# A change to a kernel

A Trainium2 kernel in raw Bass. Each change is traced through the code before it is run; then its result is given, and at the end why.

## The inputs

From the reference program:

~~~python
D_MODEL = 1024
BATCH = 1
SEQ = 512
DEPTH = 1
CONV_W = D_MODEL // 2
N_HEADS = 8
HEAD_DIM = (D_MODEL - CONV_W) // N_HEADS
ATTN_W = N_HEADS * HEAD_DIM
IN_COLS = 3 * CONV_W + 3 * ATTN_W
CONV_K = 3
D_FF = 2816
PLE_DIM = 256
DILATED_PAIRS = ((128, 1), (512, 4), (2048, 16))
BLOCK = 128
EPS = 1e-6
MIX_WIDTH = D_MODEL
A_HEADS = 4
A_DV = MIX_WIDTH // 2 // A_HEADS
A_DK = A_DV // 2
B_HEADS = 4
B_DV = MIX_WIDTH // 2 // B_HEADS
B_DK = B_DV // 2
A_QK = A_HEADS * A_DK
A_V = A_HEADS * A_DV
B_QK = B_HEADS * B_DK
B_V = B_HEADS * B_DV
GLA_RANK = 16
GLA_GATE_TEMP = 16.0
CONV_W_2 = 3
CHUNK = 64
IN_WIDTHS = (2 * A_QK, A_V, A_V, 4 * A_HEADS, B_QK, B_QK, B_V, B_V, 2 * GLA_RANK)
IN_COLS_2 = 2 * A_QK + A_V + A_V + 4 * A_HEADS + B_QK + B_QK + B_V + B_V + 2 * GLA_RANK
_drawn_inputs = setup_inputs
def setup_inputs(seed=0):
    out = dict(first_inputs(seed))
    for name, value in second_inputs(seed + 1).items():
        if name != "x":
            out[name + "_2"] = value
    return out
def setup_inputs(seed=0):
    import zlib
    import numpy as np
    out = dict(_drawn_inputs(seed))
    spreads = {}
    factors = {'conv_b': 7.12,
     'ffn_conv_b': 8.0,
     'g_ple': 6.096,
     'mlstm_conv_b_2': 4.954,
     'mlstm_norm_2': 3.201,
     'gla_b_2': 34.865,
     'ffn_conv_b_2': 6.084,
     'gla_norm_2': 5.644}
    for name, (base, spread) in spreads.items():
        noise = np.random.default_rng([zlib.crc32(name.encode()), seed]).standard_normal(out[name].shape)
        drawn = base * np.exp(spread * noise) if base else spread * noise
        out[name] = __import__('jax').numpy.asarray(drawn.astype(out[name].dtype))
    for name, factor in factors.items():
        out[name] = (out[name] * factor).astype(out[name].dtype)
    return out
~~~

## The kernel

This version passes the check below. Parts that the changes do not touch are left out, as marked.

~~~python
from contextlib import ExitStack
import concourse.bass as bass
from concourse import mybir
F32 = mybir.dt.float32
F32R = mybir.dt.float32r
ALU = mybir.AluOpType
ACT = mybir.ActivationFunctionType
P = 128
T = 512
NT = T // P
D = 1024
DK = D // P
# ... lines 13 to 17 left out
HD = 64
H2 = 4
# ... lines 20 to 23 left out
BIG = (256, 128)
SMALL = (64, 32, 16, 8, 4, 2, 1)
NL = len(BIG) + len(SMALL)
# ... lines 27 to 38 left out
class Stage:
    def __init__(self, sem, base):
        self.sem = sem
        self.base = base
# ... lines 43 to 64 left out
def tokens(j, n=1):
    return slice(j * P, (j + n) * P)
def build(nc, dram, out):
    ctx = ExitStack()
    with ctx:
        base = [(nc.sbuf_base + 63) // 64 * 64]
        def put(name, shape, dt, at=None):
            size = 4
            for s in shape[1:]:
                size *= s
            if at is None:
                at = base[0]
                base[0] += (size + 31) // 32 * 32
            return nc.alloc_sbuf_tensor_at(name, shape, dt, offset=at)
        KB = 1024
        X = put("X", [P, DK, T], F32)
        S_at = base[0]
        SH = put("SH", [P, FC, T], F32R)
        SL = put("SL", [P, FC, T], F32R)
        A_at = base[0]
        AH = put("AH", [P, DK, T], F32R)
        AL = put("AL", [P, DK, T], F32R)
        WL_at = base[0]
# ... lines 88 to 90 left out
        TMP_at = base[0]
        TMP = put("TMP", [P, 4, T], F32)
        PAD = put("PAD", [P, 2, T + 2], F32)
        ACC = put("ACC", [P, T], F32)
        SQ = put("SQ", [P, 2, T], F32)
        RS = put("RS", [P, T], F32)
        PRM = put("PRM", [P, NPRM], F32)
        CST = put("CST", [P, 3, P], F32)
# ... lines 99 to 106 stand in the diff
        YH = put("YH", [P, DK, T], F32R, S_at)
        YL = put("YL", [P, DK, T], F32R, S_at + 16 * KB)
        YC = put("YC", [P, CK, T], F32, S_at + 8 * KB)
        QT = put("QT", [P, CK, T], F32, S_at + 32 * KB)
        KT = put("KT", [P, CK, T], F32, S_at + 40 * KB)
        V = put("V", [P, NT, CW], F32, S_at + 48 * KB)
        BT = put("BT", [P, H1, T], F32, S_at + 56 * KB)
        YA = put("YA", [P, NT, CW], F32, S_at + 72 * KB)
        QH = put("QH", [P, CK, T], F32R, S_at + 24 * KB)
        QL = put("QL", [P, CK, T], F32R, S_at + 32 * KB)
        KH = put("KH", [P, CK, T], F32R, VA_at)
        KL = put("KL", [P, CK, T], F32R, S_at + 40 * KB)
        SC = put("SC", [P, 2, T], F32, S_at + 80 * KB)
        PT = put("PT", [P, 2, T], F32, S_at + 84 * KB)
        RQ = put("RQ", [P, 4, T], F32, S_at + 16 * KB)
        SCORES = (SC[:, 0, :], SC[:, 1, :], SEL[:, 0:T], SEL[:, T:2 * T])
        TURNED = (PT[:, 0, :], PT[:, 1, :], STK[:], PAD[:, 1, 2:T + 2])
# ... lines 124 to 131 left out
        PH = put("PH", [P, 2, T], F32R, TMP_at + 4 * KB)
        PL = put("PL", [P, 2, T], F32R, TMP_at)
        SG = put("SG", [P, DK, T], F32, S_at + 32 * KB)
        PP = put("PP", [P, DK, T], F32, S_at + 48 * KB)
        GH = put("GH", [P, DK, T], F32R, S_at)
        GL = put("GL", [P, DK, T], F32R, S_at + 16 * KB)
        R = S_at + 32 * KB
        VB = put("VB", [P, NT, CW], F32, R)
        YB = put("YB", [P, H2, T], F32, R + 8 * KB)
        AO = put("AO", [P, NT, CW], F32, R + 16 * KB)
        KQT = put("KQT", [P, 2, 2, T], F32, R + 24 * KB)
        XG = put("XG", [P, 2, T], F32, R + 32 * KB)
        SAB = put("SAB", [P, 2, 2, T], F32, R + 32 * KB)
        LVB = put("LVB", [P, 2, 2, T], F32, R + 40 * KB)
        STB = put("STB", [P, 2, T], F32, R + 44 * KB)
        LM = put("LM", [P, 7 * HD], F32, R + 48 * KB)
        AK = put("AK", [P, 2, T], F32, R + 52 * KB)
        LVS = put("LVS", [P, 7, 2, T], F32, A_at)
        AQ = put("AQ", [P, 2, T], F32, A_at + 28 * KB)
# ... lines 151 to 156 stand in the diff
        MIX2 = put("MIX2", [P, DK, T], F32, A_at)
        PS = ctx.enter_context(nc.psum_tensor("PS", [P, 8, T], F32))
        CUMP = PS[:, 2:4, :]
        pb = [PS[:, i, :] for i in range(8)]
        def sem(name):
            return ctx.enter_context(nc.semaphore(name))
        def prm(name, i=0, rows=slice(0, P)):
# ... lines 164 to 169 left out
        def ge(eng, s, v, more=0):
            if isinstance(s, Stage):
                s, more = s.sem, more + s.base
            eng.wait_ge(s, v + more)
        def wait(eng, s, i, per, v):
            if per * i + v > 0:
                ge(eng, s, per * i + v)
        CG = COL[:, 0:128].rearrange("p (t g r) -> p t g r", t=NT, g=4)
        BSS, MSS, DN, NRM = COL[:, 128:144], COL[:, 144:160], COL[:, 164:172], COL[:, 172:204]
        LOGS = (TMP[:, 0:2, :], AQ[:])
        MINS = (TMP[:, 2:4, :], AK[:])
        DIST = ((TMP[:, 2:4, :], AO[:, 0:2, :]), (TMP[:, 2:4, :], KQT[:, 0, :, :]))
        def near_sums(n):
            k = 2 * (n % 2)
            return TMP[:, k:k + 2, 7 * HD:8 * HD]
# ... lines 185 to 191 left out
        MROWS = (PAD[0:8, 1, 0:T], SQ[0:8, 0, :])
# ... lines 193 to 207 left out
        def stages(w, names, per, fewer=()):
            s, counts = sem(f"s_{w}"), [per - (n in fewer) for n in names]
            return {n: Stage(s, sum(counts[:i])) for i, n in enumerate(names)}
# ... lines 211 to 225 left out
        for w in ("pad", "t1", "ta", "t3", "act", "up", "h", "sh", "sl"):
            s_chunk = sem(f"s_ffn_{w}")
            FS["ffn"][w], FS["ffn2"][w] = Stage(s_chunk, 0), Stage(s_chunk, FC)
# ... lines 229 to 233 left out
        s_kqc, s_xgc = sem("s_kqc"), sem("s_xgc")
        s_brr, s_bsr, s_ym, s_yg = sem("s_brr"), sem("s_bsr"), sem("s_ym"), sem("s_yg")
        s_num = sem("s_num")
# ... lines 237 to 242 stand in the diff
        s_y2p = sem("s_y2p")
        STAB = (TMP[:, 2:4, :], STB)
        HSUM, HROOT = (2, 7, 7, 7), (3, 2, 7, 7, 7, 7, 7, 7)
        HTILE = tuple(RQ[:, e % 4, :] for e in range(6)) + (SQ[:, 0, :], SQ[:, 1, :])
# ... lines 247 to 253 left out
        (s_sel, s_row, s_rw8, s_gabs, s_stk, s_stt, s_cols, s_dup, s_msk, s_gpr, s_lax, s_xg, s_lm) = (
            sem(f"s_{w}") for w in ("sel", "row", "rw8", "gabs", "stk", "stt", "cols", "dup", "msk", "gpr", "lax",
                                      "xg", "lm"))
        s_vb, s_aof, s_dd, s_ee, s_lv, s_gs, s_gb, s_sad, s_sao, s_go, s_oc, s_ybq = (
            sem(f"s_{w}") for w in ("vb", "aof", "dd", "ee", "lv", "gs", "gb", "sad", "sao", "go", "oc", "ybq"))
        s_apad, s_a1, s_a3, s_aqk, s_br, s_va, s_zero = (
            sem(f"s_{w}") for w in ("apad", "a1", "a3", "aqk", "br", "va", "zero"))
        s_bc, s_ms2, s_ad, s_w, s_sw, s_mo, s_hb, s_hf, s_hst, s_gn, s_y2t, s_y2h, s_y2l = (
# ... lines 262 to 271 left out
        def _(sp):
            def load_x(k):
                sp.dma_start(X[:, k:k + 2, :], dram["x"][:, k:k + 2, :]).then_inc(s_xin[k // 2], 16)
            sp.dma_start(RAW[:, 0, :], dram["w"][0]).then_inc(s_raw[0], 16)
            load_x(0)
            sp.dma_start(PRM[:], dram["params"]).then_inc(s_prm, 16)
            for k in range(2, DK, 2):
                load_x(k)
            for u in range(1, NU):
# ... lines 281 to 283 left out
                sp.dma_start(RAW[:, slot, 0:width], dram["w"][u, :, 0:width]).then_inc(s_raw[slot], 16)
                if u == 1:
                    sp.dma_start(CST[:], dram["consts"]).then_inc(s_cst, 16)
                if u == NS:
                    sp.dma_start(BT[:], dram["bias"]).then_inc(s_bt, 16)
# ... lines 289 to 293 left out
        def _(pool):
            def split(u):
# ... lines 296 to 302 left out
                nc.gpsimd.tensor_tensor(WL[:, slot, 0:width], RAW[:, slot, 0:width],
                                        WH[:, slot, 0:width].bitcast(F32), ALU.subtract).then_inc(s_split, 1)
# ... lines 305 to 328 left out
            for m in range(H2):
                pool.wait_ge(s_y2h, m + 1)
                nc.gpsimd.tensor_tensor(YL[:, H2 + m, :], BR[:, m, :], YH[:, H2 + m, :].bitcast(F32),
                                        ALU.subtract).then_inc(s_y2p, 1)
# ... lines 333 to 338 left out
        def _(pe):
# ... lines 340 to 420 left out
            def head_sums(ht):
# ... lines 422 to 425 left out
                else:
                    pe.wait_ge(s_qk, 2 * ht)
# ... lines 428 to 477 left out
            def score_step(n):
                i, ht = NT - 1 - n % NT, n // NT
                w = (i + 1) * P
                if i == NT - 1:
                    pe.wait_ge(s_ql, 2 * ht + 2)
# ... lines 483 to 500 left out
            def value_step(n):
                i, ht = NT - 1 - n % NT, n // NT
# ... lines 503 to 685 left out
            def level_step(n):
                p, j = divmod(n, NT)
                if j == 0:
                    pe.wait_ge(s_lv, NL * (p + 1))
# ... lines 690 to 692 left out
                for m in range(7):
                    kq = level(3 + m) if m < 6 else KQT[:, p, :, :]
                    for u in range(2):
                        c = slice(j * P + u * HD, j * P + (u + 1) * HD)
                        for hh in range(2):
                            r = slice(hh * HD, (hh + 1) * HD)
                            ins = nc.tensor.matmul(PS[u * HD:(u + 1) * HD, hh, m * HD:(m + 1) * HD],
                                                   kq[r, 0, c], kq[r, 1, c], start=True, stop=True)
                ins.then_inc(s_gs, 1)
                if n:
                    pe.wait_ge(s_sao, n)
                for l, c in ((2, tokens(j)), (1, tokens(j ^ 1)), (0, slice(2 * P, T) if j < 2 else slice(0, 2 * P))):
                    kq = level(l)
                    for hh in range(2):
                        r = slice(hh * HD, (hh + 1) * HD)
                        ins = nc.tensor.matmul(PS[:, 2 + hh, c], kq[r, 0, tokens(j)], kq[r, 1, c],
                                               start=True, stop=True)
                ins.then_inc(s_gb, 1)
            def mix_step(n):
# ... lines 712 to 719 left out
                for hh in range(2):
                    h = 2 * p + hh
                    for i in range(NT):
                        ins = nc.tensor.matmul(PS[:, 6 + hh, tokens(i)], SAB[:, n % 2, hh, tokens(i)],
# ... lines 724 to 726 left out
            def turn_stack():
                pe.wait_ge(s_stk, 1)
                pe.wait_ge(s_stkd, 1)
                pe.wait_ge(s_oc, 1)
                for t in range(NT):
                    ins = nc.tensor.transpose(pb[6][:, tokens(t)], STK[:, tokens(t)], IDENT)
# ... lines 733 to 745 stand in the diff
                    ready(u)
                ks = range(4 * half, 4 * half + 4)
                ins = col_tiles(u, ks, ks, o, GH, GL, start=(half == 0), stop=(half == 1))
# ... lines 749 to 784 left out
            def state_bank(d, i):
                n = NT * d + i
                return PS[:, 4 + n // 3, (n % 3) * (DV + 1):(n % 3 + 1) * (DV + 1)]
            def lstm_scores(n):
# ... lines 789 to 800 stand in the diff
                    pe.wait_ge(s_oc, 2)
                    pe.wait_ge(s_brr, 2)
                for d in range(2):
                    pe.wait_ge(s_sw, 2 * n + d + 1)
# ... lines 805 to 807 left out
                    for i in tiles:
# ... lines 809 to 812 left out
                        ins = nc.tensor.matmul(state_bank(d, i), WT[:, n % 3, d, tokens(i)], VA[:, j, h, :],
# ... lines 814 to 827 left out
            def turn_output(n):
# ... lines 829 to 839 left out
                src = YB[:, n, :] if n < H2 else YM[:, n - H2, :]
# ... lines 841 to 886 left out
        def _(act):
            n_ac = [0]
            def link(ins):
                n_ac[0] += 1
                ins.then_inc(s_ac, 1)
                act.wait_ge(s_ac, n_ac[0])
            A = nc.scalar.activation
            def norm_tile(n, gain, i, per, j, hi, x=None, split=True):
                src = at(X, i, j, per) if x is None else x
                if split:
                    wait(act, s_x[n], i, per, j + 1)
                    A(at(hi, i, j, per), src, ACT.Copy, scale=prm_at(gain, 0, i, per, j)).then_inc(s_gh[n].sem, 1)
                wait(act, s_acc[n], i, per, j - 1)
                A(SQ[:, j % 2, :], src, ACT.Square).then_inc(s_sq[n].sem, 1)
            def root_of_columns(n):
                ge(act, s_ms[n], 1)
                A(RCOL, pb[6][:, 0:NT], ACT.Sqrt, bias=prm("eps", 3), scale=2.0 ** -20).then_inc(s_sd[n].sem, 1)
                ge(act, s_rs[n], 1)
                for t in range(2, NT):
                    A(DIAG[:, t, :], IDENT, ACT.Copy, scale=RCOL[:, t:t + 1]).then_inc(s_adiag[n].sem, 1)
            def norm_root(n, bank=6):
                ge(act, s_ms[n], 1)
                A(RS[:], pb[bank], ACT.Sqrt, bias=EPS_C).then_inc(s_sd[n].sem, 1)
            act.wait_ge(s_prm, 16)
            for k in range(DK):
                if k % 2 == 0:
                    act.wait_ge(s_xin[k // 2], 16)
                A(AH[:, k, :], X[:, k, :], ACT.Copy, scale=prm("g_mix", k)).then_inc(s_gh["mix"].sem, 1)
            for k in range(DK):
                if k >= 2:
                    ge(act, s_acc["mix"], k - 1)
                A(SQ[:, k % 2, :], X[:, k, :], ACT.Square).then_inc(s_sq["mix"].sem, 1)
            ge(act, s_ms["mix"], 1)
            A(RC, pb[2][:, 0:NT], ACT.Sqrt, bias=EPS_C).then_inc(s_rcd, 1)
            act.wait_ge(s_rsp, 1)
            A(RS[:], pb[3], ACT.Copy).then_inc(s_sd["mix"].sem, 1)
# ... lines 923 to 929 left out
            def column_roots(ht):
                if ht:
                    act.wait_ge(s_hsp, 2 * ht)
                for e in (2 * ht, 2 * ht + 1):
                    act.wait_ge(s_hms, 2 * ht + 2)
                    q, c = e % 2 == 0, slice(8 * (e % 2), 8 * (e % 2) + 8)
                    A(HCOL[:, c], pb[HSUM[ht]][:, c], ACT.Sqrt, bias=EPS64_C if q else EPS_C,
                      scale=1.0 if q else 1.0 / HD).then_inc(s_hsd, 1)
            def head_high(e):
                act.wait_ge(s_qk, e + 1)
                A((KH if e % 2 else QH)[:, e // 2, :], (KT if e % 2 else QT)[:, e // 2, :], ACT.Copy
                  ).then_inc(s_qh, 1)
# ... lines 942 to 948 left out
            for t in range(NT):
                A(V[:, t, :], pb[4 + t], ACT.Copy, scale=RC[:, t:t + 1]).then_inc(s_v, 1)
# ... lines 951 to 956 left out
            def conv_square(j):
# ... lines 958 to 962 left out
                A(SQ[:, j % 2, :], YC[:, j, :], ACT.Square).then_inc(s_ycsq, 1)
# ... lines 964 to 967 left out
            def conv_high(j):
                act.wait_ge(s_yn, j + 1)
                A(YH[:, j, :], CN[:, j % 2, :], ACT.Copy).then_inc(s_ynh, 1)
            def exponents(n):
                w = (NT - n % NT) * P
                for hh in range(2):
                    e, sc = 2 * n + hh, SCORES[2 * (n % 2) + hh][:, 0:w]
                    act.wait_ge(s_nm, e + 1)
                    A(sc, sc, ACT.Exp, bias=NM[:, e:e + 1], accum_out=DEN[:, e:e + 1]).then_inc(s_e, 1)
            def turned(n):
                w = (NT - n % NT) * P
                for hh in range(2):
# ... lines 980 to 982 left out
                    A(TURNED[2 * (n % 2) + hh][:, 0:w], pb[4 + hh][:, 0:w], ACT.Copy).then_inc(s_ptc, 1)
            for n in range(PAIRS + 1):
# ... lines 985 to 1009 left out
                if n == 9:
                    act.wait_ge(s_ycms, 1)
                    A(CCOL, CONV[:, 0:NT], ACT.Sqrt, bias=EPS_C, scale=float(D) / CW).then_inc(s_ycsd, 1)
# ... lines 1013 to 1042 left out
            for b in range(CK):
                A(YH[:, CK + b, :], pb[4 + b], ACT.Copy, scale=prm("g_oa", b)).then_inc(s_yh, 1)
# ... lines 1045 to 1047 left out
            for m in range(DK):
                ge(act, s_x["ffn"], m + 1)
                A(AH[:, m, :], X[:, m, :], ACT.Copy, scale=prm("g_ffn", m)).then_inc(s_gh["ffn"].sem, 1)
            for m in range(DK):
                if m >= 2:
                    ge(act, s_acc["ffn"], m - 1)
                A(SQ[:, m % 2, :], X[:, m, :], ACT.Square).then_inc(s_sq["ffn"].sem, 1)
            def ffn(f, norm, func, down):
                S = FS[f]
                norm_root(norm)
                def chunk(i, j):
# ... lines 1059 to 1065 left out
                    A(at(SH, i, j, 2), TMP[:, 2 + j, :], ACT.Copy).then_inc(S["sh"].sem, 1)
# ... lines 1067 to 1070 left out
                if f == "ffn":
                    ge(act, S["sl"], FC)
                    act.dma_start(PIN[:], dram["p"]).then_inc(s_pin, 16)
                    act.wait_ge(s_pin, 16)
                    for q in range(2):
                        A(PH[:, q, :], PIN[:, q, :], ACT.Copy).then_inc(s_ph, 1)
                def tile(i, j):
                    if f == "ffn":
                        norm_tile("ple", "g_ple", i, 2, j, AH)
                    else:
# ... lines 1081 to 1084 left out
                        A(at(MIX2, i, j, 2), pb[4 + j], ACT.Copy, scale=prm_at("fpost2", 0, i, 2, j)
# ... lines 1086 to 1089 left out
            for m in range(DK):
# ... lines 1091 to 1094 left out
                A(PP[:, m, :], pb[PBANK[m % 4]], ACT.Copy).then_inc(s_pp, 1)
                if m == 3:
                    norm_root("ple")
                    act.dma_start(SEL[64:96, 0:H2 * P], dram["gla_w"]).then_inc(s_sel, 16)
            for m in range(DK + 2):
                if m < DK:
                    act.wait_ge(s_pgt, m + 1)
                    A(SG[:, m, :], TMP[:, m % 2, :], ACT.Sigmoid).then_inc(s_sg, 1)
                if m >= 2:
                    norm_tile("mix2", "pre2", (m - 2) // 2, 2, m % 2, GH)
# ... lines 1105 to 1111 stand in the diff
                A(LOGS[g // 2][:, g % 2, :], pb[2 + g % 2], ACT.Abs, bias=prm("glab", g)).then_inc(s_gr, 1)
            def gate_exp(p):
                act.wait_ge(s_gr, 2 * (p + 1))
                A(LOGS[p], LOGS[p], ACT.Exp, scale=-1.0).then_inc(s_gx, 1)
            def gate_log(p):
                act.wait_ge(s_gx, p + 1)
                A(LOGS[p], LOGS[p], ACT.Ln, bias=ONE_C).then_inc(s_lax, 1)
            rows = slice(0, 8)
            act.wait_ge(s_row, 1)
            A(ROW[0], SQ[rows, 0, :], ACT.Identity, bias=prm("gib", 0, rows)).then_inc(s_gabs, 1)
            link(A(ROW[1], SQ[32:40, 0, :], ACT.Identity, bias=prm("gfb", 0, slice(32, 40))))
            link(A(ROW[2], ROW[1], ACT.Abs))
            link(A(ROW[2], ROW[2], ACT.Exp, scale=-1.0))
# ... lines 1125 to 1128 left out
            A(ROW[2], ROW[2], ACT.Ln, bias=ONE_C[rows]).then_inc(s_rw8, 1)
            def stack_row():
                act.wait_ge(s_gabs, 2)
                A(STK[32:40, :], ROW[1], ACT.Copy).then_inc(s_stk, 1)
            def gate_columns():
                act.wait_ge(s_stt, 1)
                link(A(CG, pb[6].rearrange("p (t g r) -> p t g r", t=NT, g=4)[:, :, :, 0:8], ACT.Copy))
                A(CG[:, :, 2:4, :], CG[:, :, 2:4, :], ACT.Exp, scale=-1.0).then_inc(s_cols, 1)
            def keys_copied(p):
                act.wait_ge(s_dup, 2 * (p + 1))
                A(KQT[:, p, :, :], PS[:, 0:2, :], ACT.Copy).then_inc(s_kqc, 1)
            def sums_copied(p):
                act.wait_ge(s_xg, 2 * (p + 1))
                A(CUMP, XG[:], ACT.Copy).then_inc(s_xgc, 1)
# ... lines 1143 to 1146 left out
            for t in range(NT):
                A(VB[:, t, :], pb[4 + t], ACT.Copy, scale=RC[:, t:t + 1]).then_inc(s_vb, 1)
# ... lines 1149 to 1154 left out
            def conv_first_tap(m):
                dst = (AQ if m < 2 else AK)[:, m % 2, :]
                act.wait_ge(s_apad, m + 1)
                A(dst, conv_source(m), ACT.Identity, bias=prm("mcb", m), scale=prm("mcw", 4 + m)).then_inc(s_a1, 1)
            def conv_gate(m):
                dst = (AQ if m < 2 else AK)[:, m % 2, :]
                act.wait_ge(s_a3, m + 1)
                A(dst, dst, ACT.Silu).then_inc(s_aqk, 1)
            def heads_out(p):
                act.wait_ge(s_go, NT * (p + 1))
                act.wait_ge(s_lv, NL * (p + 1))
                A(YB[:, 2 * p:2 * p + 2, :], PS[:, 6:8, :], ACT.Copy).then_inc(s_oc, 1)
            def far_copied(n):
# ... lines 1168 to 1170 left out
                A(SAB[:, n % 2, :, :], PS[:, 2:4, :], ACT.Copy).then_inc(s_sao, 1)
            def near_copied(n):
# ... lines 1173 to 1175 left out
                for u in range(2):
                    r = slice(u * HD, (u + 1) * HD)
                    ins = A(SAB[r, n % 2, :, j * P + u * HD:j * P + (u + 1) * HD], near_sums(n)[r], ACT.Copy)
                ins.then_inc(s_sad, 1)
            for l in range(NL):
                decay_step(0, l)
            act.wait_ge(s_used, UNITS["ao"][0] + 4)
            act.wait_ge(s_lv, NL)
# ... lines 1184 to 1199 left out
            for l in range(NL):
                decay_step(1, l)
                for m in taps.get(l, ()):
# ... lines 1203 to 1210 stand in the diff
                  scale=RC[:, t:t + 1]).then_inc(s_va, 1)
            for n in range(NT, 2 * NT):
                far_copied(n)
                near_copied(n)
            def high_gated(heads):
                for m in heads:
                    act.wait_ge(s_yg, m + 1)
                    A(YH[:, H2 + m, :], BR[:, m, :], ACT.Copy).then_inc(s_y2h, 1)
            def high_turned(heads):
                for m in heads:
                    act.wait_ge(s_y2t, H2 + m + 1)
                    A(YH[:, m, :], pb[TBANK[H2 + m]], ACT.Copy, scale=prm("mnorm", m)).then_inc(s_y2h, 1)
            def stabilisers_copied(h):
# ... lines 1224 to 1229 left out
                for d in range(2):
                    A(STAB[h % 2][:, d, :], pb[d], ACT.Copy).then_inc(s_bcc, 1)
            def scaled_states(h):
                act.wait_ge(s_hb, h + 1)
                for i in range(NT):
                    m = NT + i
                    ins = A(TMP[:, h % 2, tokens(i)], NUM[:, m, 0:DV], ACT.Copy, scale=DN[:, m:m + 1])
# ... lines 1237 to 1242 stand in the diff
                    if j == 0:
                        act.wait_ge(s_bcc, 2 * h + 2)
                    for d in range(2):
                        c = CG[:, j, d, h + H2 * d:h + H2 * d + 1]
                        act.wait_ge(s_ad, 2 * n + d + 1)
                        off = slice((j + 1) * P, T) if d == 0 else slice(0, j * P)
                        if off.stop > off.start:
                            A(WT[:, n % 3, d, off], STAB[h % 2][:, d, off], ACT.Exp, bias=c)
                        A(WT[:, n % 3, d, tokens(j)], WT[:, n % 3, d, tokens(j)], ACT.Exp).then_inc(s_w, 1)
                    if j == 2 and h < H2 - 1:
                        stabilisers_copied(h + 1)
                if n and n % NT == 0:
# ... lines 1255 to 1258 left out
                    for b, c in ((0, 3), (1, 3), (2, 2)):
                        A(NUM[:, 3 * b:3 * b + c, :].rearrange("p q c -> p (q c)"),
                          PS[:, 4 + b, 0:c * (DV + 1)], ACT.Copy).then_inc(s_num, 1)
                if n % NT == 2 and n > NT:
                    scaled_states(n // NT - 1)
                if n == 7:
                    act.wait_ge(s_ybq, 1)
                    A(BSS, BSS, ACT.Sqrt, bias=EPS_C, scale=1.0 / DV).then_inc(s_gn, 1)
# ... lines 1267 to 1273 left out
            A(MSS, MSS, ACT.Sqrt, bias=EPS_C, scale=1.0 / DV).then_inc(s_gn, 1)
            high_turned(range(0, H2))
            for m in range(DK):
                act.wait_ge(s_used, UNITS["wo2"][0] + m + 1)
                norm_tile("post", None, m // 2, 2, m % 2, None, x=pb[m % WB], split=False)
                A(MIX[:, m, :], pb[m % WB], ACT.Copy, scale=prm("post2", m)).then_inc(s_mix, 1)
# ... lines 1280 to 1287 left out
        def _(dve):
            V_ = nc.vector
            n_vc = [0]
            def link(ins):
                n_vc[0] += 1
                ins.then_inc(s_vc, 1)
                dve.wait_ge(s_vc, n_vc[0])
            def low(n, gain, i, per, j, hi, lo):
# ... lines 1296 to 1299 left out
            def add_square(n, i, per, j):
                wait(dve, s_sq[n], i, per, j + 1)
                if i == 0 and j == 0:
                    V_.tensor_copy(ACC[:], SQ[:, 0, :]).then_inc(s_acc[n].sem, 1)
                else:
                    wait(dve, s_acc[n], i, per, j)
                    V_.tensor_tensor(ACC[:], ACC[:], SQ[:, j % 2, :], ALU.add).then_inc(s_acc[n].sem, 1)
# ... lines 1307 to 1339 left out
            def spread_roots(ht):
                dve.wait_ge(s_hsd, 2 * ht + 2)
# ... lines 1342 to 1349 left out
            def head_low(e):
                dve.wait_ge(s_qh, e + 1)
                V_.tensor_tensor((KL if e % 2 else QL)[:, e // 2, :], (KT if e % 2 else QT)[:, e // 2, :],
                                 (KH if e % 2 else QH)[:, e // 2, :].bitcast(F32), ALU.subtract).then_inc(s_ql, 1)
# ... lines 1354 to 1377 left out
            def conv_sum(j):
                dve.wait_ge(s_ycsq, j + 1)
                if j == 0:
                    V_.tensor_copy(ACC[:], SQ[:, 0, :]).then_inc(s_ycacc, 1)
                else:
                    dve.wait_ge(s_ycacc, j)
                    V_.tensor_tensor(ACC[:], ACC[:], SQ[:, j % 2, :], ALU.add).then_inc(s_ycacc, 1)
            def attention_out(n):
                i, ht = NT - 1 - n % NT, n // NT
# ... lines 1387 to 1406 left out
            for n in range(PAIRS + 2):
                if n < PAIRS:
                    i, ht = NT - 1 - n % NT, n // NT
# ... lines 1410 to 1490 left out
            for b in range(CK):
                dve.wait_ge(s_yh, b + 1)
                V_.scalar_tensor_tensor(YL[:, CK + b, :], pb[4 + b], prm("g_oa", b),
                                        YH[:, CK + b, :].bitcast(F32), ALU.mult, ALU.subtract).then_inc(s_yl, 1)
# ... lines 1495 to 1507 left out
            def ffn(f, norm, down):
# ... lines 1509 to 1515 left out
                def chunk(i, j):
# ... lines 1517 to 1536 left out
                    V_.tensor_tensor(at(SL, i, j, 2), TMP[:, 2 + j, :], at(SH, i, j, 2).bitcast(F32),
                                     ALU.subtract).then_inc(S["sl"].sem, 1)
# ... lines 1539 to 1581 left out
            V_.tensor_tensor(SQ[:, 0, :], pb[1], RS[:], ALU.mult).then_inc(s_row, 1)
# ... lines 1583 to 1589 left out
            def gate_rows(part):
# ... lines 1591 to 1594 left out
                if part == 1:
                    link(V_.tensor_tensor_scan(BRV[:, ::-1], LF[:, ::-1], LF[:, ::-1], 0.0, ALU.add, ALU.min))
                    V_.tensor_tensor(CF, IG, B, ALU.subtract)
                    V_.tensor_tensor(CB, IG, BRV, ALU.subtract).then_inc(s_gabs, 1)
                if part == 2:
# ... lines 1600 to 1603 left out
                    V_.tensor_tensor(STK[96:104, :], BRV, MB, ALU.add).then_inc(s_stkd, 1)
# ... lines 1605 to 1610 left out
            def cumulated(g):
# ... lines 1612 to 1616 left out
                c, low, log = XG[:, d, :], MINS[p][:, d, :], LOGS[p][:, d, :]
                if d == 0:
                    V_.tensor_tensor_scan(c, low, log, 0.0, ALU.add, ALU.subtract).then_inc(s_xg, 1)
                else:
                    V_.memset(c[:, 0:1], 0.0)
                    V_.tensor_tensor_scan(c[:, 1:T], low[:, 0:T - 1], log[:, 0:T - 1], 0.0,
                                          ALU.add, ALU.subtract).then_inc(s_xg, 1)
# ... lines 1624 to 1630 left out
            def distance(p, l):
# ... lines 1632 to 1634 left out
                if l >= 2:
                    dve.wait_ge(s_lv, NL * p + l - 1)
                x = XG.rearrange("p d (n w) -> p (d n) w", w=2 * b)
                ref = CUMP.rearrange("p d (n w) -> p (d n) w", w=2 * b)[:, :, b - 1:b].to_broadcast([P, T // b, 2 * b])
                V_.tensor_tensor(DIST[p][l % 2].rearrange("p d (n w) -> p (d n) w", w=2 * b), x, ref,
                                 ALU.subtract).then_inc(s_dd, 1)
            def decayed(p, l):
                b = (BIG + SMALL)[l]
                g = NL * p + l
# ... lines 1644 to 1655 left out
                ins.then_inc(s_lv, 1)
# ... lines 1657 to 1659 left out
            def conv_tapped(m):
                dst, x = (AQ if m < 2 else AK)[:, m % 2, :], conv_source(m)
                dve.wait_ge(s_apad, m + 1)
                dve.wait_ge(s_a1, m + 1)
                link(V_.scalar_tensor_tensor(dst[:, 1:T], x[:, 0:T - 1], prm("mcw", m), dst[:, 1:T],
                                             ALU.mult, ALU.add))
# ... lines 1666 to 1671 stand in the diff
                                 LM.rearrange("p (o m) -> p o m", o=1).to_broadcast([P, 2, 7 * HD]), ALU.mult
                                 ).then_inc(s_msk, 1)
                dve.wait_ge(s_msk, n + 1)
                if n >= 2:
                    dve.wait_ge(s_sad, n - 1)
                V_.tensor_reduce(near_sums(n), masked.rearrange("p h (m c) -> p h c m", c=HD),
# ... lines 1678 to 1684 left out
            for l in range(NL):
                decayed(0, l)
                if l + 2 < NL:
# ... lines 1688 to 1704 left out
            for l in range(NL):
                decayed(1, l)
                if l + 2 < NL:
                    distance(1, l + 2)
                for m in scaled.get(l, ()):
                    conv_scaled(m)
                for m in tapped.get(l, ()):
# ... lines 1712 to 1719 stand in the diff
            def head_squares(y, h, sums, scratch):
                link(V_.tensor_tensor(scratch, y[:, h, :], y[:, h, :], ALU.mult))
                return V_.tensor_reduce(sums[:, NT * h:NT * h + NT], scratch.rearrange("p (i c) -> p i c", i=NT),
                                        mybir.AxisListType.X, ALU.add)
            def gated(h):
                y = YM[:, h, :].rearrange("p (i c) -> p i c", i=NT)
# ... lines 1726 to 1732 stand in the diff
                if j == 0:
                    dve.wait_ge(s_bcc, 2 * h + 2)
                if n >= 3:
                    dve.wait_ge(s_mo, n - 2)
                for d in range(2):
                    c = CG[:, j, d, h + H2 * d:h + H2 * d + 1]
                    V_.scalar_tensor_tensor(WT[:, n % 3, d, tokens(j)], STAB[h % 2][:, d, tokens(j)], c, NEG[:, d, :],
                                            ALU.add, ALU.add).then_inc(s_ad, 1)
            def weighted(n):
                j = n % NT
                dve.wait_ge(s_ms2, n + 1)
                for d in range(2):
                    dve.wait_ge(s_w, 2 * n + d + 1)
                    c = slice(j * P, T) if d == 0 else slice(0, (j + 1) * P)
# ... lines 1747 to 1749 left out
            def state_out(h):
                dve.wait_ge(s_num, 3 * h + 3)
                den = NUM[:, :, DV]
                link(V_.scalar_tensor_tensor(DN, den, -1.0, den, ALU.mult, ALU.max))
# ... lines 1754 to 1756 left out
                link(ins)
                V_.reciprocal(DN, DN).then_inc(s_hb, 1)
            def state_sum(h):
                dve.wait_ge(s_hst, h + 1)
                for i in range(NT):
                    ins = V_.scalar_tensor_tensor(YM[:, h, tokens(i)], NUM[:, i, 0:DV], DN[:, i:i + 1],
                                                  TMP[:, h % 2, tokens(i)], ALU.mult, ALU.add)
# ... lines 1764 to 1769 left out
                V_.tensor_tensor(y, y, AO[:, :, tokens(h)], ALU.mult).then_inc(s_ymo, 1)
# ... lines 1771 to 1776 left out
            def low_turned(heads):
                for m in heads:
                    dve.wait_ge(s_y2h, H2 + m + 1)
                    V_.scalar_tensor_tensor(YL[:, m, :], pb[TBANK[H2 + m]], prm("mnorm", m),
                                            YH[:, m, :].bitcast(F32), ALU.mult, ALU.subtract).then_inc(s_y2l, 1)
            for n in range(NT * H2 + 1):
# ... lines 1783 to 1785 left out
                    exponents(n)
                if n:
                    weighted(n - 1)
# ... lines 1789 to 1794 stand in the diff
                        dve.wait_ge(s_oc, 2)
                    ins = head_squares(YB, n - 1, BSS, TMP[:, 1, :])
                    if n < H2:
# ... lines 1798 to 1803 stand in the diff
                if 11 <= n < 15:
                    yb_gated(range(n - 11, n - 10))
            state_out(H2 - 1)
            state_sum(H2 - 1)
            V_.memset(PAD[:, 1, 0:1], 0.0)
            dve.wait_ge(s_gn, 2)
            link(V_.reciprocal(MSS, MSS))
# ... lines 1811 to 1818 left out
            ge(dve, s_bcast["post"], 1)
            for m in range(DK):
                dve.wait_ge(s_mix, m + 1)
                link(V_.tensor_tensor(MIX[:, m, :], MIX[:, m, :], RSP, ALU.mult))
                V_.tensor_tensor(X[:, m, :], X[:, m, :], MIX[:, m, :], ALU.add).then_inc(s_x["ffn2"].sem, 1)
                if m:
                    low("ffn2", "fpre2", (m - 1) // 2, 2, (m - 1) % 2, AH, AL)
                    add_square("ffn2", (m - 1) // 2, 2, (m - 1) % 2)
            add_square("ffn2", 3, 2, 1)
            low("ffn2", "fpre2", 3, 2, 1, AH, AL)
            ffn("ffn2", "ffn2", "down2")
            column_reciprocal("fpost")
            ge(dve, s_bcast["fpost"], 1)
            dve.wait_ge(s_mix2, DK)
            for m in range(OWN):
                V_.tensor_tensor(MIX2[:, OWN + m, :], MIX2[:, OWN + m, :], RSP, ALU.mult).then_inc(s_mn, 1)
                link(V_.tensor_tensor(pb[m], MIX2[:, m, :], RSP, ALU.mult))
                V_.tensor_tensor(X[:, m, :], X[:, m, :], pb[m], ALU.add).then_inc(s_x["fpost"].sem, 1)
def _masks(np):
    r = np.arange(P)
    consts = np.zeros((P, 3, P), np.float32)
    consts[:, 0] = np.eye(P)
    consts[:, 1] = 1.0 / D
    consts[:, 2] = r[:, None] // HD == r[None] // HD
# ... lines 1843 to 1845 left out
    slopes = 2.0 ** -(8.0 * np.arange(1, H1 + 1) / H1)
    bias = (log[:, None] - slopes[None, :, None] * np.maximum(dist, 0)[:, None]).astype(np.float32)
    masks = np.zeros((P, 7, HD), np.float32)
    s, t = r[:, None] % HD, np.arange(HD)[None]
# ... lines 1850 to 1862 stand in the diff
def _row_units(np, w):
    return w.reshape(4, 2, P, T).transpose(0, 2, 1, 3).reshape(4, P, 2 * T)
def _half_units(np, w):
    v = _column_units(np, w).reshape(4, 2, P, 2, T).transpose(3, 0, 2, 1, 4).reshape(2, 4, P, UW)
    return np.concatenate([v[0, 2:4], v[0, 0:2], v[1]], axis=0)
def _down_units(np, w):
    k, c = w.shape
    v = w.reshape(k // P, P, c // P, P).transpose(2, 1, 0, 3)
    out = np.zeros((c // P * 4, P, UW), w.dtype)
    a = 0
    for q, n in enumerate(DOWN_TILES):
        out[q::4, :, 0:n * P] = v[:, :, a:a + n].reshape(c // P, P, n * P)
        a += n
    return out
def _layout(np, a):
# ... lines 1878 to 1880 left out
    conv = np.stack([_column_units(np, x) for x in (cc, cx, cb)], axis=1).reshape(12, P, UW)
    gate_up = lambda x, y: np.stack([_column_units(np, x), _column_units(np, y)], axis=1).reshape(2 * FC, P, UW)
    proj = _column_units(np, g("w_ple_proj")).reshape(2, 4, P, 2 * P).transpose(0, 2, 1, 3).reshape(2, P, UW)
    o = np.cumsum([0, 512, 512, 512, 16, 256, 256, 512, 512, 32])
    aqk, av, ao, ag, bq, bk, bv, br, blr = (w2[:, o[i]:o[i + 1]] for i in range(9))
    small = np.zeros((D, P), w2.dtype)
# ... lines 1887 to 1902 left out
    def put(name, v, rows=slice(0, P)):
        prm[rows, PCOLS[name]:PCOLS[name] + v.shape[1]] = v
# ... lines 1905 to 1907 left out
    for name, src in (("g_mix", "g_mix"), ("g_ffn", "g_ffn"), ("g_ple", "g_ple"), ("pre2", "norm_mix_pre_2"),
                      ("post2", "norm_mix_post_2"), ("fpre2", "norm_ffn_pre_2"), ("fpost2", "norm_ffn_post_2"),
                      ("g_oc", "g_out_conv"), ("g_oa", "g_out_attn"), ("cb", "conv_b"), ("mcb", "mlstm_conv_b_2"),
                      ("fcb", "ffn_conv_b"), ("fcb2", "ffn_conv_b_2"), ("mnorm", "mlstm_norm_2"),
                      ("gnorm", "gla_norm_2")):
        put(name, cols(g(src).reshape(-1)))
    for name, src in (("cw", "conv_w"), ("mcw", "mlstm_conv_w_2"), ("fcw", "ffn_conv_w"), ("fcw2", "ffn_conv_w_2")):
# ... lines 1915 to 1922 left out
def kernel(**inputs):
# ... lines 1924 to 1928 left out
    consts, bias, masks, sel, neg = _masks(np)
# ... lines 1930 to 1934 left out
    dram = {k: nc.dram_tensor(f"in_{k}", v.shape, F32, kind="ExternalInput").ap() for k, v in arrays.items()}
# ... lines 1936 to 1940 left out
~~~

## The check

Each version is built for the chip and then run in the instruction-level simulator with its race detector on. The run must end, and the outputs must be finite and agree with the reference within bounds. A version can fail by a data race, a semaphore race, a deadlock, NaN or inf, wrong values, a read of memory that it has not written, or a refusal by the build. The simulator fills memory that was never written with NaN and refuses most reads of bytes that still belong to an earlier tile.

## Change 1, to the kernel above

~~~diff
--- before.py
+++ after.py
@@ -99,8 +99,12 @@
         COL = put("COL", [P, 256], F32)
         VA_at = base[0]
         VA = put("VA", [P, NT, H2, DV + 1], F32)
+        STK_at = base[0]
         STK = put("STK", [P, T], F32)
+        MSTK = put("MSTK", [P, T], F32R, STK_at)
+        SEL_at = base[0]
         SEL = put("SEL", [P, 8 * P], F32)
+        SELR = put("SELR", [P, 8 * P], F32R, SEL_at)
         NEG = put("NEG", [P, 2, P], F32)
         assert base[0] <= nc.sbuf_usable_end, (base[0], nc.sbuf_usable_end)
         IDENT, INVD, BONE = (CST[:, i, :] for i in range(3))
@@ -151,6 +155,9 @@
         BR = put("BR", [P, H2, T], F32, A_at)
         NUM = put("NUM", [P, 2 * NT, DV + 1], F32, A_at + 17 * KB)
         YM = put("YM", [P, H2, T], F32, R + 24 * KB)
+        KQH = (put("KQH0", [P, 2, T], F32R, R + 24 * KB), put("KQH1", [P, 2, T], F32R, A_at + 8 * KB))
+        AKL = put("AKL", [P, 2, T], F32R, R + 52 * KB)
+        AQL = put("AQL", [P, 2, T], F32R, A_at + 28 * KB)
         ROWS = put("ROWS", [P, 4, T], F32, VA_at)
         WT = put("WT", [P, 3, 2, T], F32, R + 32 * KB)
         MIX = put("MIX", [P, DK, T], F32, S_at + 32 * KB)
@@ -237,6 +244,8 @@
         s_firsthi, s_first, s_rsp, s_hsp, s_hbt, s_ycsp, s_ycb = (
             sem(f"s_{w}") for w in ("firsthi", "first", "rsp", "hsp", "hbt", "ycsp", "ycb"))
         s_qh, s_ql, s_wod, s_woc, s_xw = sem("s_qh"), sem("s_ql"), sem("s_wod"), sem("s_woc"), sem("s_xw")
+        s_msh, s_msl = Stage(s_qh, 8), Stage(s_ql, 8)
+        s_kqh, s_kql = Stage(s_qh, 8 + 3), Stage(s_ql, 8 + 2)
         s_nr, s_stkd, s_ymo = sem("s_nr"), sem("s_stkd"), sem("s_ymo")
         CBANK = (4, 5, 7, 6)
         s_ybr = sem("s_ybr")
@@ -733,13 +742,15 @@
                 ins.then_inc(s_stt, 1)
             def stabilisers(h):
                 if h == 0:
-                    pe.wait_ge(s_zero, 32)
+                    pe.wait_ge(s_zero, 48)
                     pe.wait_ge(s_msk, 2 * NT)
+                    ge(pe, s_msl, 2)
                 else:
                     pe.wait_ge(s_bcc, 2 * h)
                 for d in range(2):
-                    r = h + H2 * d
-                    ins = nc.tensor.matmul(pb[d], SEL[0:8, r * P:(r + 1) * P], MROWS[d], start=True, stop=True)
+                    r = slice(64 * d, 64 * d + 40)
+                    q = (h + H2 * d) * P
+                    ins = nc.tensor.matmul(pb[d], SELR[r, q:q + P], MSTK[r, :], start=True, stop=True)
                 ins.then_inc(s_bc, 1)
             def half_unit(u, o, half):
                 if half == 0:
@@ -789,12 +800,16 @@
                 h, j = divmod(n, NT)
                 hp, ht = (h % 2) * HD, h // 2
                 if n == 0:
-                    pe.wait_ge(s_aqk, 4)
                     pe.wait_ge(s_sao, 2 * NT)
                 if n >= 2:
                     pe.wait_ge(s_sw, 2 * (n - 1))
-                nc.tensor.matmul(pb[2 + n % 2], AK[hp:hp + HD, ht, tokens(j)], AQ[hp:hp + HD, ht, :],
-                                 start=True, stop=True).then_inc(s_ms2, 1)
+                if n in (0, 2 * NT):
+                    ge(pe, s_kql, 2 * ht + 2)
+                r = slice(hp, hp + HD)
+                kh, qh, kl, ql = KQH[ht][r, 0, :], KQH[ht][r, 1, :], AKL[r, ht, :], AQL[r, ht, :]
+                nc.tensor.matmul(pb[2 + n % 2], kh[:, tokens(j)], qh, start=True, stop=False)
+                nc.tensor.matmul(pb[2 + n % 2], kl[:, tokens(j)], qh, start=False, stop=False)
+                nc.tensor.matmul(pb[2 + n % 2], kh[:, tokens(j)], ql, start=False, stop=True).then_inc(s_ms2, 1)
             def lstm_mix(n):
                 h, j = divmod(n, NT)
                 if n == 0:
@@ -1105,7 +1120,9 @@
             norm_root("mix2", 2)
             A(RC, pb[3][:, 0:NT], ACT.Sqrt, bias=EPS_C).then_inc(s_rcd, 1)
             act.dma_start(LM[:], dram["masks"]).then_inc(s_lm, 16)
-            act.dma_start(SEL[0:8, :], dram["selectors"][0:8, :]).then_inc(s_zero, 16)
+            for d in range(2):
+                act.dma_start(SEL[64 * d:64 * d + 40, d * H2 * P:(d + 1) * H2 * P],
+                              dram["selectors"][40 * d:40 * d + 40, :]).then_inc(s_zero, 16)
             act.dma_start(NEG[:], dram["negmask"]).then_inc(s_zero, 16)
             def gate_abs(g):
                 act.wait_ge(s_gm, g + 1)
@@ -1203,8 +1220,18 @@
                     conv_first_tap(m)
                 if l == 0:
                     gate_columns()
+            act.wait_ge(s_stkd, 1)
+            A(MSTK[0:8, :], MROWS[0], ACT.Copy).then_inc(s_msh.sem, 1)
+            A(MSTK[64:72, :], MROWS[1], ACT.Copy).then_inc(s_msh.sem, 1)
+            A(SQ[64:72, 1, :], MROWS[1], ACT.Copy).then_inc(s_msh.sem, 1)
             for m in range(4):
                 conv_gate(m)
+            def score_high(ht):
+                for w, src in enumerate((AK, AQ)):
+                    act.wait_ge(s_aqk, ht + (3 if w == 0 else 1))
+                    A(KQH[ht][:, w, :], src[:, ht, :], ACT.Copy).then_inc(s_kqh.sem, 1)
+            act.wait_ge(s_lv, 2 * NL)
+            score_high(0)
             act.wait_ge(s_used, UNITS["av"][0] + 4)
             for t in range(NT):
                 A(VA[:, t, :, 0:DV], pb[4 + t].rearrange("p (h c) -> p h c", h=H2), ACT.Copy,
@@ -1237,6 +1264,8 @@
                 ins.then_inc(s_hst, 1)
             stabilisers_copied(0)
             heads_out(1)
+            act.wait_ge(s_gs, 2 * NT)
+            score_high(1)
             for n in range(NT * H2 + 1):
                 if n < NT * H2:
                     h, j = divmod(n, NT)
@@ -1666,6 +1695,11 @@
                 V_.scalar_tensor_tensor(dst[:, 0:T - 1], x[:, 1:T], prm("mcw", 8 + m), dst[:, 0:T - 1],
                                         ALU.mult, ALU.add).then_inc(s_a3, 1)
             masked = TMP[:, 0:2, 0:7 * HD]
+            def score_low(ht):
+                for w, (src, low) in enumerate(((AK, AKL), (AQ, AQL))):
+                    ge(dve, s_kqh, 2 * ht + w + 1)
+                    V_.tensor_tensor(low[:, ht, :], src[:, ht, :], KQH[ht][:, w, :].bitcast(F32), ALU.subtract
+                                     ).then_inc(s_kql.sem, 1)
             def near_summed(n):
                 dve.wait_ge(s_gs, n + 1)
                 V_.tensor_tensor(masked, PS[:, 0:2, 0:7 * HD],
@@ -1712,8 +1746,14 @@
                     conv_tapped(m)
             dve.wait_ge(s_stk, 1)
             V_.memset(VA[:, :, :, DV:DV + 1], 1.0).then_inc(s_va, 1)
+            ge(dve, s_msh, 3)
+            V_.tensor_tensor(MSTK[32:40, :], MROWS[0], MSTK[0:8, :].bitcast(F32), ALU.subtract).then_inc(s_msl.sem, 1)
+            V_.tensor_tensor(MSTK[96:104, :], SQ[64:72, 1, :], MSTK[64:72, :].bitcast(F32), ALU.subtract
+                             ).then_inc(s_msl.sem, 1)
             for n in range(NT, 2 * NT):
                 near_summed(n)
+                if n == NT + 1:
+                    score_low(0)
             dve.wait_ge(s_gb, 2 * NT)
             for m in range(2):
                 gate_read(m)
@@ -1726,7 +1766,7 @@
                 r = MSS[:, NT * h:NT * h + NT].rearrange("p (i o) -> p i o", o=1).to_broadcast([P, NT, DV])
                 dve.wait_ge(s_ymo, h + 1)
                 V_.tensor_tensor(y, y, r, ALU.mult).then_inc(s_ym, 1)
-            dve.wait_ge(s_zero, 32)
+            dve.wait_ge(s_zero, 48)
             dve.wait_ge(s_go, 2 * NT)
             def exponents(n):
                 h, j = divmod(n, NT)
@@ -1789,6 +1829,8 @@
                     if n % NT == 1 and n > NT:
                         state_out(n // NT - 1)
                     if n % NT == 3 and n > NT:
+                        if n < 2 * NT:
+                            dve.wait_ge(s_ms2, 2 * NT)
                         state_sum(n // NT - 1)
                 if 1 <= n <= H2:
                     if n == 1:
@@ -1798,6 +1840,8 @@
                         link(ins)
                     else:
                         ins.then_inc(s_ybq, 1)
+                    if n == H2 - 1:
+                        score_low(1)
                 if n == 8:
                     dve.wait_ge(s_gn, 1)
                     V_.reciprocal(BSS, BSS).then_inc(s_bsr, 1)
@@ -1850,13 +1894,14 @@
     for m, b in enumerate(SMALL[1:]):
         masks[:, m] = (s // (2 * b) == t // (2 * b)) & (s // b != t // b)
     masks[:, 6] = 2.0 * (s == t)
-    sel = np.zeros((P, 8, P), np.float32)
-    for i in range(8):
-        sel[i, i] = -1.0
+    sel = np.zeros((2, 40, H2, P), np.float32)
+    for h in range(H2):
+        sel[0, h, h] = sel[0, 32 + h, h] = -1.0
+        sel[1, H2 + h, h] = sel[1, 32 + H2 + h, h] = -1.0
     neg = np.zeros((P, 2, P), np.float32)
     neg[:, 0] = np.where(r[:, None] <= r[None], 0.0, -1e30)
     neg[:, 1] = np.where(r[:, None] >= r[None], 0.0, -1e30)
-    return consts, bias, masks.reshape(P, 7 * HD), sel.reshape(P, 8 * P), neg
+    return consts, bias, masks.reshape(P, 7 * HD), sel.reshape(80, H2 * P), neg
 def _column_units(np, w):
     k, c = w.shape
     return w.reshape(k // P, P, c // P, P).transpose(2, 1, 0, 3).reshape(c // P, P, k)
~~~

### Trace

1. Hunks in order.
 - Names: `MSTK` over `STK`, `SELR` over `SEL`. `KQH[0]` at R+24 KB, `KQH[1]` at A_at+8 KB, `AKL` over `AK`, `AQL` over `AQ`.
 - Semaphores: stages on `s_qh` (bases 8, 11) and on `s_ql` (bases 8, 10).
 - PE: the stabiliser matmul takes 40 rows at partition 0 or 64. Scores become three F32R matmuls into `pb[2 + n % 2]`, and the `s_aqk` wait goes.
 - ACT: two selector DMAs, three row copies, `score_high(0)` and `score_high(1)`.
 - DVE: two low rows, `score_low(0)` and `score_low(1)`, `s_zero` at 48, and `s_ms2` before `state_sum`.
 - Host: `sel` becomes [80, 512].

2. Semaphore bases. `head_high(e)` and `head_low(e)` run e = 0..7 (CK = 4), so each semaphore reaches 8. `s_qh` then gets 3 row copies (11) and four score copies (15). `s_ql` gets 2 (10) and four (14). ACT alone raises the first and DVE alone the second, and both are strict FIFO by the Trainium skill's page on TensorE. `s_msh` 3 means 11, and `s_kqh` with `2 * ht + w + 1` means 12..15. `s_msl` 2 means 10, and `s_kql` with `2 * ht + 2` means 12 and 14. No threshold can be met early.

3. Selector bytes. DMA d=0 writes SEL[0:40, 0:512] and d=1 writes SEL[64:104, 512:1024]. Does either hit the `gla_w` rows, SEL[64:96, 0:512]? The columns differ for d=1 and the partitions for d=0. PE reads SELR[0:40, h*128..] and SELR[64:104, (h+4)*128..], exactly the written bytes. Three DMAs give 48, which both visible waits ask for in full.

4. Selector values. `sel[0, h, h]` and `sel[0, 32 + h, h]` choose high and low row h. `sel[1, H2 + h, h]` chooses row 4+h, matching the old r = h + H2*d. The high row plus the low row give M, and the result is -M as before. All other weights are zero.

5. Rows 8..31 and 72..95 of `MSTK` are also read. Could they be NaN? They are STK bytes, and `turn_stack` already transposes `STK[:, tokens(t)]` over all 128 partitions against IDENT. Whether these rows are written cannot be settled on the printed lines. Zero weights remove their finite contents. Rows 36..39 of the low block are written too, as `MSTK[32:40]` has eight rows.

6. MSTK against STK readers. ACT reaches the copies after `gate_columns`, which waits `s_stt` 1, the end of the PE transposes. `turn_stack` itself waited for `s_stkd`, and the copies wait for it again. The DVE writes of rows 32:40 and 96:104 follow `s_msh` 3, which sits behind ACT's own earlier STK write. PE waits `s_msl` 2, and that also implies the ACT copies.

7. DVE quadrants. The first subtract reads PAD[0:8] and MSTK[0:8], both quadrant 0. The second reads SQ[64:72] and MSTK[64:72], both quadrant 2. That is what the extra SQ copy serves, so the two-input hang of the Trainium skill's page on VectorE does not apply. Does ACT's write to SQ[64:72, 1, :] meet a live reader? Visible users at this time are SQ[:, 0] rows; `conv_source` is left out, so its buffers cannot be settled.

8. `KQH[0]` is 4 KB at R+24..28 KB, the same as KQT[:, 0]. That is also `DIST[1][1]`. ACT writes it after `act.wait_ge(s_lv, 2 * NL)` = 18, when every `decayed(1, l)` has finished. Level steps for p=1 use KQT[:, 1] at R+28..32. PE reads of KQT[:, 0] for p=0 had to end before the p=1 distances went into it. This one closes.

9. YM[:, 0] and YM[:, 1] cover `KQH[0]`. The first visible writer is `state_sum(0)` at n=7. There n < 8, so DVE waits `s_ms2` 8, and scores 0..7 (heads 0 and 1) are the only PE readers. `state_sum(1)` at n=11 comes later on the same queue. Does the wait deadlock? Score 7 needs `s_sw` 12, that is `weighted(5)`, and DVE has issued `weighted(6)` before the wait. The mix ahead of it needs at most `weighted(6)`. No visible cycle.

10. `KQH[1]` is A_at+8..12 KB, inside LVS. `score_high(1)` stands after `heads_out(1)`, which waits `s_go` 8 and `s_lv` 18, and then waits `s_gs` 8. LVS reads are over. BR ends at A_at+8 KB and NUM begins at A_at+17 KB, so neither touches it while scores 8..15 run.

11. In-place lows. `AKL[:, ht]` = AK - high at the same addresses. The DVE waits for the ACT copy that read AK, stage value 2ht+w+1. The ACT copy waited `s_aqk` ht+3 for keys (m = 2+ht) and ht+1 for queries (m = ht), and all four gates precede it. The first PE score waits `s_kql` 2, a chain that covers the removed `s_aqk` wait. n=8 waits 4.

12. Does the order block? `score_low(0)` on DVE comes after near_summed(5) and needs `score_high(0)`, which needs only `s_lv` and the gates, all fed by earlier DVE work. `near_summed` does not need ACT beyond `s_sad` n-1: for n=5 that is 4, the p=0 copies, and for n=6 it is 5, which ACT raises after the VA copies. Those need `s_used`, a PE projection ahead of the DVE wait. `score_low(1)` at n=3 needs `score_high(1)`, before ACT's loop. It closes on the printed lines.

13. Operands. High and low tensors are written as F32R and read at partitions 0 or 64 with 64 rows. The stabiliser operands use 40 rows from 0 or 64. Each score group has start, middle and stop in one bank, 512 columns. The missing low-by-low term is negligible. SELR holds -1 and 0, which reduced precision preserves. Whether the builder objects to F32R names filled through F32 aliases is not something the Trainium skill says.

14. Forecast: a pass. The riskiest new access is `state_sum(0)` writing YM over the high keys, closed by `dve.wait_ge(s_ms2, 2 * NT)`. What remains open is the unseen use of SQ[:, 1] and the F32R alias rule.

Verdict before the run: it passes the check (chance of passing: 75 in 100).

### Result

The version read memory that it had not written, or went out of bounds.

~~~text
RuntimeError: Attempt to read data for sbuf tensor SELR_69 (id: 26) accessed memory that's potentially conflicting with
  - SEL_68 (line 78, 
~~~

## Trying a fix

The message, cut after `(line 78, `, says a read through `SELR_69` met bytes that still belong to `SEL_68`. Both names share one address. The two selector DMAs write `SEL`, nothing writes `SELR`, and the new stabiliser matmul reads `SELR[r, q:q + P]`; that changed operand sets off the fault. The same matmul repeats the slip: `MSTK[r, :]` reads 40 rows per half, but only 0 to 7, 32 to 39, 64 to 71 and 96 to 103 are written as `MSTK`; the rest belong to `STK`. A repair must write every byte read under the F32R names. In-place ACT copies do so, as `head_low` already turns `QT` into `QL`. Splitting the matmul would put different row tiles into one PSUM bank.

~~~diff
--- before.py
+++ after.py
@@ -1222,4 +1222,9 @@
                     gate_columns()
             act.wait_ge(s_stkd, 1)
+            act.wait_ge(s_zero, 48)
+            for d in range(2):
+                r, c = slice(64 * d, 64 * d + 40), slice(d * H2 * P, (d + 1) * H2 * P)
+                A(SELR[r, c], SEL[r, c], ACT.Copy)
+            link(A(MSTK[:], STK[:], ACT.Copy))
             A(MSTK[0:8, :], MROWS[0], ACT.Copy).then_inc(s_msh.sem, 1)
             A(MSTK[64:72, :], MROWS[1], ACT.Copy).then_inc(s_msh.sem, 1)
~~~

Both matmul operands become fully written under their F32R names. The copies precede the three counted row copies, so `s_msh` 3 and then `s_msl` 2 cover them for PE; no stage count changes. `link` orders the full copy before the row copies, and `gate_columns` has already waited for the transposes of `STK`. No space is added. The remaining risks are left-out users of `STK` or `SQ[:, 1, :]`, and a later fault that this early stop hid. Chance of passing: 77 in 100.

The patched version passed the check.

The run confirms the patch as a whole against this check; the patched version was not run on a chip. By the printed code it only quiets the check: `SELR` gets back its own -1 and 0, and the extra `MSTK` rows meet zero weights. `head_low`, which the try cites, is a DVE subtract: it is a precedent for writing a second name in place, not for an ACT copy. No run tried either copy alone, so the `MSTK` half is not proven necessary. No part of the change is given up, but ACT now waits for the selector DMAs before its row copies.

## Why change 1 failed

The check's own statement decides: most reads of bytes that still belong to an earlier tile are refused, whatever value they hold. Before the change the stabiliser matmul read `SEL[0:8, ...]` under the name that the DMA wrote, and `MROWS` in place of `STK`'s bytes. On a chip, by the code, the DMA wait already leaves the same selectors in those bytes, so only the checker objects (not run).

The trace in hindsight. Step 3 went wrong on the name, not on the addresses. It showed that PE reads "exactly the written bytes" and stopped at addresses. Step 13 came upon the question, "F32R names filled through F32 aliases", but treated it as an unknown of the builder and left it open. The stated check already answers it. A search of the diff for a write to `SELR` finds none, while `KQH`, `AKL` and `AQL` are each written under their own names.

Step 5 has the same gap for `MSTK`. Its reasoning about finite contents and zero weights bears on values, not on ownership: in the printed lines, rows 8:32 and 72:96 have no write under that name. The failing run reported only `SELR`, so whether the check refuses these rows too was not shown by itself. The patched version covers it with `link(A(MSTK[:], STK[:], ACT.Copy))` before the row copies. Step 14's forecast of a pass was wrong: it listed the alias rule as open, yet ranked the write to `YM` as the riskiest access.

To carry over. When a change adds a second tensor name over a live buffer, for another dtype or for any other reason, list the writes made under the new name and compare their partitions and columns with every read under it. Matching addresses, landed data and zero weights do not satisfy this simulator's ownership check.
